# A change to a kernel

A Trainium2 kernel in raw Bass. Each change is traced through the code before it is run; then its result is given, and at the end why.

## The inputs

From the reference program:

~~~python
D_MODEL = 1024
BATCH = 1
SEQ = 256
DEPTH = 2
DEC_BATCH = 8
DEC_SEQ = 8
PAST_LEN = 2048
PAGE_SIZE = 128
N_MIXERS = 2
N_HGRN_LAYERS = (DEPTH + 1) // 2
N_SSM_LAYERS = DEPTH // 2
HGRN_EXPAND = 128
HGRN_HEADS = D_MODEL // HGRN_EXPAND
HGRN_DK = HGRN_EXPAND
HGRN_DV = D_MODEL // HGRN_HEADS
HGRN_FD = HGRN_HEADS * HGRN_DK
HGRN_ID = HGRN_HEADS * HGRN_DV
HGRN_CHUNK = 64
SSM_GROUP = 16
SSM_GROUPS = D_MODEL // SSM_GROUP
SSM_STATE = 64
D_FF = 2816
N_EXPERTS = 8
TOP_K = 2
D_FF_EXPERT = 2816
NORM_EPS = 1e-6
kernel_name = 'hgrn2_s5_hybrid_decoder_step'
~~~

The reference program's inputs, by name, type and shape:

~~~text
x_prompt: float32 [1, 256, 1024]
x_sample: float32 [8, 8, 1024]
state_hgrn: float32 [1, 8, 8, 128, 128]
state_ssm_re: float32 [1, 8, 64, 64]
state_ssm_im: float32 [1, 8, 64, 64]
c_prompt: float32 [1, 1024]
c_sample: float32 [8, 1024]
norm_w: float32 [2, 2, 1024]
ada_w: float32 [2, 1024, 6144]
ada_b: float32 [2, 6144]
hgrn_w_in: float32 [1, 1024, 4096]
hgrn_lb: float32 [1, 1024]
hgrn_gnorm: float32 [1, 128]
hgrn_w_out: float32 [1, 1024, 1024]
ssm_a_re: float32 [1, 64, 64]
ssm_a_im: float32 [1, 64, 64]
ssm_log_dt: float32 [1, 64]
ssm_b_re: float32 [1, 64, 64, 16]
ssm_b_im: float32 [1, 64, 64, 16]
ssm_c_re: float32 [1, 64, 16, 64]
ssm_c_im: float32 [1, 64, 16, 64]
ssm_d: float32 [1, 1024]
ssm_w_glu: float32 [1, 1024, 2048]
ffn_w_in: float32 [1, 1024, 5632]
ffn_w_out: float32 [1, 2816, 1024]
moe_w_router: float32 [1, 1024, 8]
moe_b_router: float32 [1, 8]
moe_w_in: float32 [1, 8, 1024, 5632]
moe_w_out: float32 [1, 8, 2816, 1024]
final_norm_w: float32 [1024]
~~~

## The kernel

This version passes the check below. Parts that the changes do not touch are left out, as marked.

~~~python
from contextlib import ExitStack
import concourse.bass as bass
from concourse import mybir
# ... lines 4 to 9 stand in the diff
P = 128
D = 1024
KT = D // P
NP = 256
NB = 8
NS = 8
T = NP + NB * NS
TT = 3
TOK = [P, P, NB * NS]
NC = 1 + NB
H = 8
BLK = 8
NBLK = P // BLK
FF = 2816
FT = FF // P
NE = 8
GP = 32
# ... lines 27 to 33 stand in the diff
PI_A, PI_B, PI_C = 6.28125, 0.0019350051879882812, 3.0199157e-07
ROUND = 12582912.0
C_ID, C_BEFORE, C_ONE, C_CAUSAL = (128 * i for i in range(4))
# ... lines 37 to 39 left out
C_IOTA = 842
C_W = 970
# ... lines 42 to 48 left out
def trunk(nc, I, outs, prep):
    with ExitStack() as ctx:
        def sb(name, shape, dt=F32):
            return ctx.enter_context(nc.sbuf_tensor(name, shape, dt))
        sems = {}
        def sem(name):
            if name not in sems:
                sems[name] = ctx.enter_context(nc.semaphore(name))
            return sems[name]
        PS = ctx.enter_context(nc.psum_tensor("PS", [P, 8, 512], F32))
        const = sb("const", [P, C_W])
# ... lines 60 to 66 left out
        rstd = sb("rstd", [P, T])
        root = sb("root", [P, T])
        gtmp = sb("gtmp", [P, KT * NB * NS])
        work = sb("work", [P, 1024])
# ... lines 71 to 73 left out
        sT = sb("sT", [P, 19, GP])
        ring = sb("ring", [P, RING, SLAB])
        zero16 = sb("zero16", [P, 512], BF16)
        wr = sb("wr", [P, KT, NE])
        br = sb("br", [1, NE])
# ... lines 79 to 85 stand in the diff
                n *= k
            assert off + n <= AR, (off + n, AR)
            v = arena[0:parts, off:off + n]
            if len(shape) == 1:
                return v
            names = "abcd"[:len(shape)]
            return v.rearrange(f"p ({' '.join(names)}) -> p {' '.join(names)}", **dict(zip(names, shape)))
        ident = const[:, C_ID:C_ID + P]
# ... lines 94 to 124 left out
        W8 = KT * T
        hq, hg, hk, hf, hb = (ar(W8 * i, H, T) for i in range(5))
        hbflat = ar(W8 * 4, W8)
        o0 = 5 * W8
        hv = ar(o0, TT, D)
        hkt = ar(o0 + 3072, TT, D)
# ... lines 131 to 134 left out
        vmask = ar(o0 + 12288, NB, P)
        st0 = ar(o0 + 13312, NB, H, P)
        decp = ar(o0 + 21504, H)
# ... lines 138 to 159 stand in the diff
        def layer_mod(layer, part):
            a = layer * 48 + part * 8
            return mod[:, a:a + 8, :]
# ... lines 163 to 167 left out
        s_fin = s_hout + 4
        s_fout = s_fin + 22
        s_mod2 = s_fout + 16
# ... lines 171 to 186 stand in the diff
                units += [(i, "J", J) for J in (2 * m + 1, 2 * m + 2) if J < NBLK] + [(i, "r", m)]
        tiles = (2, 0, 1)
        unit_end = {i: max(u for u, x in enumerate(units) if x[0] == i) + 1 for i in range(TT)}
        unit_first = {i: min(u for u, x in enumerate(units) if x[0] == i) for i in range(TT)}
# ... lines 191 to 194 left out
        def finals(eng, A, w):
# ... lines 196 to 201 left out
        def rotate(step, tt, dst, src, tmp, w, op_re, op_im, which=(0, 1)):
            gs = slice(2 * w, 2 * w + 2)
            def parts(x):
                s = x[:, :, NP:T].rearrange("p j (b t) -> p j b t", b=NB)
                return [x[:, :, 0:NP], s]
# ... lines 207 to 219 left out
        def _(sp):
            def put(n, src, dst=None, more=0):
                sp.wait_ge(slab_credit, n + 1 + more)
                if dst is None:
                    dst = ring[:, n % RING, :].rearrange("p (k c) -> p k c", k=KT)
                sp.dma_start(dst, src).then_inc(slab_in[n % RING], 16)
            def load(dst, src, name):
                sp.dma_start(dst, src).then_inc(sem(name), 16)
# ... lines 228 to 269 left out
            sp.wait_ge(sem("state1_ready"), 2)
            sp.dma_start(outs[2].rearrange("l b h d e -> d (l b h) e"), st1).then_inc(sem("hgrn_out"), 16)
            sp.wait_ge(sem("state0_new"), H)
            sp.dma_start(outs[5].rearrange("l b h d e -> d (l b h) e"),
                         st0.rearrange("p b h e -> p (b h) e")).then_inc(sem("hgrn_out"), 16)
            sp.wait_ge(sem("hgrn_out"), 32)
            sp.wait_ge(sem("o_ready"), 1)
            load(kept, prep, "ld_kept")
            with sp.Fori(0, 5) as i:
                for j in range(4):
                    col = (j % 2) * FF + (1 + j // 2) * 256
                    put(s_fin + 2 + j, fw[:, :, bass.ds(i * 512 + col, 256)], more=i * 4)
            fo = I["ffn_w_out"].rearrange("l (k p) n -> p (l k) n", p=P)
            with sp.Fori(0, 4) as i:
                for j in range(4):
                    half = j % 2
                    n = s_fout + j
                    put(n, fo[:, half * 11:half * 11 + 11, bass.ds(i * 256 + (j // 2) * P, P)],
                        ring[:, n % RING, 0:11 * P].rearrange("p (k c) -> p k c", k=11), more=i * 4)
            with sp.Fori(0, 4) as i:
                for j in range(4):
                    put(s_mod2 + j, ada[:, KT:2 * KT, bass.ds(i * 1024 + 2048 + j * 256, 256)], more=i * 4)
            gw = I["ssm_w_glu"].rearrange("l (k p) n -> p (l k) n", p=P)
            with sp.Fori(0, 2) as i:
                for j in range(4):
                    put(s_glu + j, gw[:, :, bass.ds(i * 512 + (j % 2) * D + (j // 2) * 256, 256)], more=i * 4)
            sp.wait_ge(sem("fout_ready"), 1)
            for a in range(2):
# ... lines 298 to 323 stand in the diff
            sp.wait_ge(sem("stored"), 32)
            sp.wait_ge(sem("s5_out"), 64)
        @block.tensor
        def _(pe):
            def tr(out, in_, k):
                return pe.matmul(out, in_, ident[0:k, 0:k], start=True, stop=True)
            def arrived(n, more=0):
                pe.wait_ge(slab_in[n % RING], (n // RING + 1) * 16 + more * 16)
            pe.sem_inc(slab_credit, RING - 1)
            pe.wait_ge(sem("ld_const"), 16)
            pe.wait_ge(sem("ld_rows"), 80)
            tr(PS[:, 4, 0:49], rowA, 49)
            tr(PS[:, 4, 64:160], rowB, 96).then_inc(sem("vecs_psum"), 1)
# ... lines 337 to 341 left out
            for i in range(TT):
                for half in range(2):
                    if i == 2:
                        pe.wait_ge(sem("x_turned"), half + 1)
                    for k in range(4):
                        kk = half * 4 + k
# ... lines 348 to 400 left out
            def norm():
# ... lines 402 to 407 left out
                pe.wait_ge(sem("h_ready"), norms[0])
            norm()
            with pe.Fori(0, 3) as s:
                for h in range(H):
                    pe.wait_ge(sem("hin_credit"), s * H + h + 1)
                    if h % 2 == 0:
                        pe.wait_ge(slab_in[h // 2], s * 16 + (s_hin // RING + 1) * 16)
# ... lines 415 to 445 left out
            for u, (i, kind, m) in enumerate(units):
# ... lines 447 to 455 left out
                for h in range(H):
# ... lines 457 to 461 left out
                    else:
                        at = (m * H + h) * nb
# ... lines 464 to 489 left out
                for part in range(H * n // 512):
# ... lines 491 to 493 left out
                    for h in range(part * 512 // n, (part + 1) * 512 // n):
                        at = (h * n) % 512
# ... lines 496 to 554 left out
            pe.wait_ge(sem("mid_ready"), FT)
# ... lines 556 to 608 left out
            pe.wait_ge(sem("z_ready"), 1)
            with pe.Fori(0, 2) as i:
                for pr in range(2):
# ... lines 612 to 614 left out
                    for sub in range(2):
                        pe.wait_ge(sem("glu_credit"), i * 4 + pr * 2 + sub + 1)
                        for m in (1, 0):
                            for k in range(KT):
                                last = pe.matmul(PS[:, 2 * sub + m, 0:T],
                                                 ring[:, (n + m) % RING, k * 256 + sub * P:k * 256 + sub * P + P],
                                                 hT[:, k, :], start=(k == 0), stop=(k == KT - 1))
                                if sub == 0 and m == 1 and k == 0:
# ... lines 623 to 629 stand in the diff
                for k in range(KT):
                    pe.matmul(PS[0:n, 4, 16 * i:16 * i + NE], hT[:, k, i * P:i * P + n], wr[:, k, :],
                              start=(k == 0), stop=False)
                last = pe.matmul(PS[0:n, 4, 16 * i:16 * i + NE], const[0:1, C_ONE:C_ONE + n], br[:],
# ... lines 634 to 636 left out
            for i in range(TT):
                for half in range(2):
                    if g >= 4:
                        pe.wait_ge(sem("htok_read"), g - 3)
                    for k in range(4):
                        last = tr(PS[0:TOK[i], g % 4, k * P:(k + 1) * P], hT[:, half * 4 + k, i * P:i * P + TOK[i]], P)
# ... lines 643 to 645 left out
            for i in range(TT):
                n = TOK[i]
                for m in range(i):
                    pe.matmul(PS[0:n, 5, 16 * i:16 * i + NE], const[:, C_ONE:C_ONE + n], rt[:, 2, m, :],
                              start=(m == 0), stop=False)
                pe.matmul(PS[0:n, 5, 16 * i:16 * i + NE], const[0:n, C_BEFORE:C_BEFORE + n], rt[0:n, 2, i, :],
                          start=(i == 0), stop=True)
            for m in range(TT):
# ... lines 654 to 718 stand in the diff
                for half in range(2):
                    if g >= 4:
                        pe.wait_ge(sem("y_ready"), g - 3)
                    for k in range(4):
                        last = tr(PS[0:TOK[i], g % 4, k * P:(k + 1) * P], hT[:, half * 4 + k, i * P:i * P + TOK[i]], P)
# ... lines 724 to 726 left out
        def _(act):
            A = nc.scalar.activation
            step = Steps(act, sem("act_step"))
            norms = [0]
            def norm():
# ... lines 732 to 736 left out
                A(hT[:], xT[:], ACT.Square).then_inc(sem("squares"), 1)
                act.wait_ge(sem("sum_psum"), norms[0])
                act.wait_ge(sem("eps_ready"), 1)
                A(root[:], PS[:, 7, 0:T], ACT.Sqrt, bias=epst[:, 0:1], scale=1.0 / D).then_inc(sem("root_ready"), 1)
            act.wait_ge(sem("ld_c"), 32)
            A(crow, crow, ACT.Silu).then_inc(sem("silu_c"), 1)
            act.wait_ge(sem("ld_ssm"), 48)
            A(ssr[:, 2, 2:4], ssr[:, 2, 0:2], ACT.Exp).then_inc(sem("dt_ready"), 1)
            act.wait_ge(sem("angles"), 1)
            A(ssr[:, 32, :], ssr[:, 43, :], ACT.Exp).then_inc(sem("mag_ready"), 1)
            A(ssr[:, 16:32, :], ssr[:, 16:32, :], ACT.Sin).then_inc(sem("sines"), 1)
            def mod_copy(q, bank):
# ... lines 749 to 751 left out
                A(modrow[:, q % 2, :], PS[0:NC, bank, :], ACT.Copy).then_inc(sem("mod_rows_read"), 1)
# ... lines 753 to 755 left out
            act.sem_inc(sem("hin_credit"), 4)
            g = 0
            for dst in (hq, hg):
                for h in range(H):
                    act.wait_ge(sem("hin_psum"), g + 1)
                    A(dst[:, h, :], PS[:, g % 4, 0:T], ACT.Silu).then_inc(sem("hin_credit"), 1)
                    g += 1
            act.wait_ge(sem("prep_stored"), 16)
            act.dma_start(st0.rearrange("p b h e -> p (b h) e"),
                          I["state_hgrn"].rearrange("l b h d e -> d (l b h) e")).then_inc(sem("ld_state"), 16)
            for h in range(H):
# ... lines 767 to 769 left out
                A(hf[:, h, :], PS[:, g % 4, 0:T], ACT.Copy).then_inc(sem("hin_credit"), 1)
# ... lines 771 to 779 left out
            A(hb, hb, ACT.Ln, bias=1.0).then_inc(sem("softplus_ready"), 1)
            act.wait_ge(sem("b_ready"), 1)
            A(hf, hb, ACT.Exp).then_inc(sem("expb_ready"), 1)
            A(decp, hb[:, :, NP - 1], ACT.Exp).then_inc(sem("dec_ready"), 1)
            A(decs, hb[:, :, NP + NS - 1::NS], ACT.Exp).then_inc(sem("dec_ready"), 1)
            a = 0
            def decay(ap):
                nonlocal a
                act.wait_ge(sem("args_ready"), a + 1)
                A(ap, ap, ACT.Exp).then_inc(sem("decays_ready"), 1)
                a += 1
            decay(hT[:])
            for u, (i, kind, m) in enumerate(units):
# ... lines 793 to 800 left out
                for part in range(H * n // 512):
                    op = o_part[i] + part
                    act.wait_ge(sem("o_psum"), op + 1)
                    hs = slice(part * 512 // n, (part + 1) * 512 // n)
                    A(hT[:, hs, i * P:i * P + n], PS[:, 4, :].rearrange("p (h t) -> p h t", t=n), ACT.Copy)\
                        .then_inc(sem("o_read"), 1)
                if i == 0:
                    act.wait_ge(sem("state_psum"), 1)
                    A(st1.rearrange("p (c h) e -> p c (h e)", c=2), PS[:, 6:8, :], ACT.Copy).then_inc(sem("state1_ready"), 1)
            act.wait_ge(sem("o_read"), 5)
            A(hbflat, hT[:].rearrange("p h t -> p (h t)"), ACT.Square).then_inc(sem("o_squares"), 1)
# ... lines 812 to 815 left out
            with act.Fori(0, FT // 2) as i:
                for c in range(2):
                    act.wait_ge(sem("gate_psum"), i * 2 + c + 1)
                    A(acts[:, c, :], PS[:, 2 * c, 0:T], ACT.Silu).then_inc(sem("silu_ready"), 1)
            norm()
            NW = GP // 2
            for w in range(NW):
                for j in range(2):
                    for a_ in range(2):
# ... lines 825 to 829 left out
                        A(ub[w % 2][a_][:, j, :], PS[:, g % 4, 0:T], ACT.Copy).then_inc(sem("bu_read"), 1)
# ... lines 831 to 838 left out
            A(fout[:, 2:6, :], PS[:, 7, :].rearrange("p (a n) -> p a n", a=4), ACT.Copy).then_inc(sem("fout_ready"), 1)
            act.wait_ge(sem("y5_read"), KT)
            A(hT[:], hT[:], ACT.Gelu_apprx_tanh).then_inc(sem("z_ready"), 1)
            with act.Fori(0, 4) as i:
                for c in range(2):
                    act.wait_ge(sem("glu_b_psum"), i * 2 + c + 1)
                    A(acts[:, c, :], PS[:, 2 * c + 1, 0:T], ACT.Sigmoid).then_inc(sem("sigmoid_ready"), 1)
            norm()
            g = 0
            for i in range(TT):
                for half in range(2):
                    act.wait_ge(sem("htok_psum"), g + 1)
                    A(htok[0:TOK[i], i, half * 512:half * 512 + 512], PS[0:TOK[i], g % 4, :], ACT.Copy)\
                        .then_inc(sem("htok_read"), 1)
# ... lines 853 to 876 stand in the diff
            V = nc.vector
            step = Steps(dve, sem("dve_step"))
            def tt(out, a, b, op):
                return V.tensor_tensor(out, a, b, op)
            norms = [0]
            def norm(scale_of, shift):
                norms[0] += 1
                n = norms[0]
                if n > 1:
                    dve.wait_ge(sem("h_ready"), n - 1)
# ... lines 887 to 891 left out
                if shift is None:
                    for k in range(KT):
                        last = V.tensor_scalar(hT[:, k, :], hT[:, k, :], scale_of[0][:, k:k + 1], None, ALU.mult)
                    last.then_inc(sem("h_ready"), 1)
# ... lines 896 to 902 left out
                last.then_inc(sem("h_ready"), 1)
            def residual(src, dt, gate, done, sem2=None):
# ... lines 905 to 1093 left out
            dve.sem_inc(sem("x_ready"), 1)
            norm((vecs[:, 8:16], layer_mod(0, 4)), layer_mod(0, 3))
            dve.sem_inc(sem("fin_credit"), 2)
# ... lines 1097 to 1102 left out
            dve.wait_ge(sem("fin_credit"), 2 + FT)
            dve.sem_inc(sem("mid_ready"), FT)
            dve.sem_inc(sem("fout_credit"), 2)
# ... lines 1106 to 1109 left out
            dve.sem_inc(sem("x_ready"), 1)
# ... lines 1111 to 1113 left out
            for w in range(NW):
# ... lines 1115 to 1119 left out
                for a in range(2):
                    first = u[a][:, :, NP::NS]
# ... lines 1122 to 1124 left out
                dve.sem_inc(sem("u_used"), 1)
# ... lines 1126 to 1134 left out
                dve.sem_inc(sem("xs_ready"), 1)
# ... lines 1136 to 1147 left out
            dve.sem_inc(sem("glu_credit"), 2)
# ... lines 1149 to 1152 left out
                    dve.wait_ge(sem("glu_credit"), 2 + dt)
                step(tt(gated[:], acts[:, dt % 2, :], PS[:, 2 * (dt % 2), 0:T], ALU.mult))
                residual(gated[:], dt, layer_mod(1, 2), sem("glu_credit"))
# ... lines 1156 to 1161 stand in the diff
            dve.wait_ge(sem("logits"), 1)
            for i in range(TT):
                last = V.tensor_copy(L[0:TOK[i], i, :], PS[0:TOK[i], 4, 16 * i:16 * i + NE])
            step(last)
            step(V.tensor_scalar(rt[:, 9, 0, :], const[:, C_IOTA:C_IOTA + NE], -1.0, float(NE), ALU.mult, ALU.add))
            rank = bc(rt[:, 9, 0, :], 1, TT)
            def best(out, lg, m, mm):
                step(V.tensor_reduce(rm[:, m, :], lg, AX.X, ALU.max))
                step(tt(t1, lg, bc(rm[:, m, :], 2, NE), ALU.is_equal))
                step(tt(t1, t1, rank, ALU.mult))
                step(V.tensor_reduce(rm[:, mm, :], t1, AX.X, ALU.max))
                step(tt(out, t1, bc(rm[:, mm, :], 2, NE), ALU.is_equal))
# ... lines 1174 to 1178 left out
            tt(rm[:, 4, :], rm[:, 2, :], rm[:, 0, :], ALU.subtract).then_inc(sem("second_less_first"), 1)
# ... lines 1180 to 1184 left out
            step(tt(t2, two_, bc(rm[:, 7, :], 2, NE), ALU.mult))
            step(tt(gate, t1, t2, ALU.add))
            dve.wait_ge(sem("places"), 1)
            for i in range(TT):
                last = V.tensor_copy(place[0:TOK[i], i, :], PS[0:TOK[i], 5, 16 * i:16 * i + NE])
            step(last)
            step(V.scalar_tensor_tensor(place, place, 1.0, chosen, ALU.add, ALU.mult))
            step(V.tensor_scalar(place, place, -1.0, None, ALU.add))
            cnt = rt[0:1, 10, 0, 0:1]
            step(V.tensor_reduce(cnt, PS[0:1, 5, 64:64 + NE], AX.X, ALU.max))
            step(V.tensor_scalar(rt[0:1, 11, 0, 0:1], cnt, float(CAP), None, ALU.is_gt))
            for k in range(2, PASSES):
# ... lines 1197 to 1227 stand in the diff
            dve.sem_inc(sem("x_ready"), 1)
            norm((vecs[:, 32:40], None), None)
            g = 0
            for i in range(TT):
                for half in range(2):
                    dve.wait_ge(sem("y_out_psum"), g + 1)
                    V.tensor_copy(yout[0:TOK[i], i, half * 512:half * 512 + 512], PS[0:TOK[i], g % 4, :])\
# ... lines 1235 to 1237 left out
        def _(pool):
            G = nc.gpsimd
            step = Steps(pool, sem("pool_step"))
            def tt(out, a, b, op):
                return G.tensor_tensor(out, a, b, op)
# ... lines 1243 to 1251 left out
            tt(sv(hT[:]), bc(sv(hb)[:, :, :, NS - 1], 3, NS), sv(hb), ALU.subtract).then_inc(sem("args_ready"), 1)
            for u, (i, kind, m) in enumerate(units):
                n = TOK[i]
                if kind == "J" and m == 1:
# ... lines 1256 to 1258 left out
                    tt(qblk[:, :, BLK:].rearrange("p h (b r) -> p h b r", r=BLK), q,
                       bc(hb[:, :, i * P + BLK - 1:i * P + P - 1:BLK], 3, BLK), ALU.subtract).then_inc(sem("args_ready"), 1)
# ... lines 1261 to 1281 left out
            for k in range(8):
                n = 2 ** k
                for c in range(0, n, 32):
# ... lines 1285 to 1293 left out
                    step(tt(c1, c1, ta, ALU.subtract))
                    step(tt(s1, s1, tb, ALU.add))
            pool.sem_inc(sem("tables_ready"), 1)
            pool.wait_ge(sem("ld_kept"), 16)
            NW = GP // 2
            for w in range(NW):
                u = ub[w % 2]
                pool.wait_ge(sem("bu_read"), 4 * w + 4)
                if w >= 2:
                    pool.wait_ge(sem("xs_used"), w - 1)
# ... lines 1304 to 1309 stand in the diff
    t = np.arange(P)[None, :]
    c[:, C_ID:C_ID + P] = s == t
# ... lines 1312 to 1320 left out
    c[:, C_IOTA:C_IOTA + P] = t
# ... lines 1322 to 1344 left out
~~~

## The check

Each version is built for the chip and then run in the instruction-level simulator with its race detector on. The run must end, and the outputs must be finite and agree with the reference within bounds. A version can fail by a data race, a semaphore race, a deadlock, NaN or inf, wrong values, a read of memory that it has not written, or a refusal by the build. The simulator fills memory that was never written with NaN and refuses most reads of bytes that still belong to an earlier tile.

## Change 1, to the kernel above

~~~diff
--- before.py
+++ after.py
@@ -4,6 +4,7 @@
 F32 = mybir.dt.float32
 I32 = mybir.dt.int32
 BF16 = mybir.dt.bfloat16
+F32R = mybir.dt.float32r
 ALU = mybir.AluOpType
 ACT = mybir.ActivationFunctionType
 AX = mybir.AxisListType
@@ -27,7 +28,8 @@
 EPS = 1e-6
 SLAB = 2048
 RING = 4
-XRING = 12
+XRING = 9
+HRING = 3
 CAP = 112
 PASSES = -(-T // CAP)
 TWO_PI = 6.283185307179586
@@ -79,7 +81,10 @@
         epst = sb("epst", [P, 1])
         npass = sb("npass", [1, 1], I32)
         AR = 34380
-        arena = sb("arena", [P, AR])
+        with nc.sbuf_tensor("arena", [P, AR], F32) as arena:
+            pass
+        NEXACT = 2 * HRING * SLAB + 2 * KT * CAP + 8 * CAP
+        exact = sb("exact", [P, NEXACT], F32R)
         def ar(off, *shape, parts=P):
             n = 1
             for k in shape:
@@ -138,22 +143,31 @@
         decs = ar(o0 + 21512, H, NB)
         mid = ar(0, FT, T)
         midf = ar(0, FT * T)
+        wparts = [exact[:, x * HRING * SLAB:(x + 1) * HRING * SLAB].rearrange("p (r n) -> p r n", r=HRING) for x in range(2)]
+        x0 = 2 * HRING * SLAB
+        hexp = [exact[:, x0 + KT * CAP * x:x0 + KT * CAP * (x + 1)].rearrange("p (k n) -> p k n", k=KT) for x in range(2)]
+        x0 += 2 * KT * CAP
+        emid = [[exact[:, x0 + 2 * CAP * (2 * b + x):x0 + 2 * CAP * (2 * b + x + 1)] for x in range(2)] for b in range(2)]
         NX = XRING - RING
-        xring = ar(0, NX, SLAB)
-        m0 = NX * SLAB
-        htok = ar(m0, TT, D)
-        hexp = ar(m0 + 3072, KT, CAP)
-        m1 = m0 + 3072 + KT * CAP
-        emid = ar(m1, FT, CAP)
-        m2 = m1 + FT * CAP
-        sig = ar(m2, 2, 2 * CAP)
-        pick = ar(m2 + 4 * CAP, TT, CAP)
-        pickg = ar(m2 + 7 * CAP, TT, CAP)
-        pickT = ar(m2 + 10 * CAP, T)
-        yexp = ar(m2 + 10 * CAP + T, D)
-        macc = ar(m2 + 10 * CAP + T + D, KT, T)
-        rt = ar(m2 + 10 * CAP + T + D + W8, 12, TT, NE)
-        rm = ar(m2 + 10 * CAP + T + D + W8 + 12 * TT * NE, 8, TT)
+        xring = ar(NEXACT, NX, SLAB)
+        x0 = NEXACT + NX * SLAB
+        htok = ar(x0, TT, D)
+        x0 += TT * D
+        sig = ar(x0, 2, 256)
+        egated = ar(x0 + 512, 2, 256)
+        x0 += 1024
+        pick = ar(x0, TT, CAP)
+        pickg = ar(x0 + TT * CAP, TT, CAP)
+        x0 += 2 * TT * CAP
+        pickT = ar(x0, T)
+        yexp = ar(x0 + T, D)
+        macc = ar(x0 + T + D, KT, T)
+        x0 += T + D + W8
+        rt = ar(x0, 12, TT, NE)
+        rm = ar(x0 + 12 * TT * NE, 8, TT)
+        x0 += 12 * TT * NE + 8 * TT
+        xplace = ar(x0, NE + 1, TT)
+        xgate = ar(x0 + (NE + 1) * TT, NE + 1, TT)
         yout = htok
         def bc(ap, axis, n):
             return ap.unsqueeze(axis).to_broadcast(list(ap.shape[:axis]) + [n] + list(ap.shape[axis:]))
@@ -171,16 +185,23 @@
         s_glu = s_mod2 + n_mod[2]
         slab_in = [sem(f"slab_in{i}") for i in range(RING)]
         slab_credit = sem("slab_credit")
-        order = [("g", 0), ("u", 0)]
         NST = FT // 2
-        for s in range(1, NST):
-            order += [("g", s), ("u", s), ("o", s - 1)]
-        order += [("o", NST - 1)]
+        order = []
+        for s in range(NST):
+            order += [("g", s), ("u", s)] + ([("o", s - 2)] if s >= 2 else [])
+        order += [("o", NST - 2), ("o", NST - 1)]
         NSL = len(order)
+        assert NSL % HRING == 0
+        uses = [sum(1 for j in range(NSL) if j % XRING == q) for q in range(XRING)]
         eindex = {k: j for j, k in enumerate(order)}
-        uses = [sum(1 for j in range(NSL) if j % XRING == s) for s in range(XRING)]
-        def eslab(slot):
-            return ring[:, slot, :] if slot < RING else xring[:, slot - RING, :]
+        def eslot(j):
+            return (j % NSL) % XRING
+        def eslab(j):
+            return xring[:, eslot(j), :] if eslot(j) < NX else ring[:, eslot(j) - NX, :]
+        def arrivals(j):
+            return (j % NSL) // XRING + 1 + (uses[eslot(j)] if j >= NSL else 0)
+        def f32(ap):
+            return ap.bitcast(F32)
         units = [(2, "r", m) for m in range(BLK)]
         for i in range(2):
             for m in range(BLK):
@@ -298,26 +319,42 @@
                 sp.dma_start(outs[3 + a].rearrange("l b (g u) s -> (l b g) (u s)", u=2), fout[0:GP, a, :]).then_inc(sem("s5_out"), 16)
                 sp.dma_start(outs[6 + a].rearrange("l (i b) (g u) s -> (b g) (l i) (u s)", i=2, u=2),
                              fout[:, 2 + 2 * a:4 + 2 * a, :]).then_inc(sem("s5_out"), 16)
+            wi = I["moe_w_in"].rearrange("l e (k p) n -> p (l e k) n", p=P)
+            wo = I["moe_w_out"].rearrange("l e (k p) n -> p (l e k) n", p=P)
+            def load_slab(j, e):
+                kind, s = order[j % NSL]
+                dst = eslab(j)
+                if kind == "o":
+                    src = wo[:, bass.ds(e * FT + s * 2, 2), :]
+                    dst = dst.rearrange("p (k c) -> p k c", k=2)
+                else:
+                    col = (FF if kind == "u" else 0) + s * 256
+                    src = wi[:, bass.ds(e * KT, KT), col:col + 256]
+                    dst = dst.rearrange("p (k c) -> p k c", k=KT)
+                sp.dma_start(dst, src).then_inc(sem(f"expert_in{eslot(j)}"), 16)
+            sp.wait_ge(sem("s5_out"), 64)
+            sp.wait_ge(sem("z_ready"), 1)
+            for j in range(XRING):
+                if j == NX:
+                    sp.wait_ge(sem("h_ready"), 4)
+                load_slab(j, 0)
             sp.wait_ge(sem("passes_known"), 1)
             n_pass = sp.value_load(npass[0:1, 0:1], min_val=1, max_val=PASSES)
-            wi = I["moe_w_in"].rearrange("l e (k p) n -> p (l e k) n", p=P)
-            wo = I["moe_w_out"].rearrange("l e (k p) n -> p (l e k) n", p=P)
+            def load_expert(it, e, following):
+                for j in range(XRING, NSL + XRING):
+                    former = j - XRING if j < NSL else max(x for x in range(NSL) if eslot(x) == eslot(j))
+                    if order[former][0] == "o":
+                        sp.wait_ge(sem("expert_credit"), it * NSL + former + 4)
+                    else:
+                        sp.wait_ge(sem("rest_ready"), it * NSL + former + 1)
+                    load_slab(j, e if j < NSL else following)
             with sp.Fori(0, n_pass) as ps:
-                with sp.Fori(0, NE) as e:
-                    it = ps * NE + e
-                    for j, (kind, s) in enumerate(order):
-                        former = j - XRING + 1 + NSL if j >= XRING else \
-                            max(x for x in range(NSL) if x % XRING == j) + 1
-                        sp.wait_ge(sem("expert_credit"), it * NSL + former)
-                        dst = eslab(j % XRING)
-                        if kind == "o":
-                            src = wo[:, bass.ds(e * FT + s * 2, 2), :]
-                            dst = dst.rearrange("p (k c) -> p k c", k=2)
-                        else:
-                            col = (FF if kind == "u" else 0) + s * 256
-                            src = wi[:, bass.ds(e * KT, KT), col:col + 256]
-                            dst = dst.rearrange("p (k c) -> p k c", k=KT)
-                        sp.dma_start(dst, src).then_inc(sem(f"expert_in{j % XRING}"), 16)
+                with sp.Fori(0, NE - 1) as e:
+                    load_expert(ps * NE + e, e, e + 1)
+                load_expert(ps * NE + NE - 1, NE - 1, 0)
+            filled = [n_pass * (NE * n * 16) + 16 for n in range(max(uses) + 1)]
+            for j in range(XRING):
+                sp.wait_ge(sem(f"expert_in{j}"), filled[uses[j]])
             sp.wait_ge(sem("y_ready"), 6)
             sp.dma_start(outs[0].rearrange("a (i p) d -> p (a i) d", p=P), yout[:, 0:2, :]).then_inc(sem("stored"), 16)
             sp.dma_start(outs[1].rearrange("b t d -> (b t) d"), yout[0:64, 2, :]).then_inc(sem("stored"), 16)
@@ -623,7 +660,7 @@
                                     last.then_inc(slab_credit, 2)
                             last.then_inc(sem("glu_b_psum" if m else "glu_a_psum"), 1)
             norm()
-            pe.sem_inc(sem("expert_credit"), NSL - 1)
+            pe.sem_inc(sem("expert_credit"), 2)
             pe.wait_ge(sem("ld_router"), 32)
             for i in range(TT):
                 n = TOK[i]
@@ -654,65 +691,94 @@
                 last = pe.matmul(PS[:, 5, 64:64 + NE], const[0:TOK[m], C_ONE:C_ONE + P], rt[0:TOK[m], 2, m, :],
                                  start=(m == 0), stop=(m == TT - 1))
             last.then_inc(sem("places"), 1)
+            def gather():
+                for half in range(2):
+                    for k in range(4):
+                        for i in range(TT):
+                            kk = half * 4 + k
+                            last = pe.matmul(PS[:, 6 + half, k * P:k * P + CAP], htok[0:TOK[i], i, kk * P:(kk + 1) * P],
+                                             pick[0:TOK[i], i, :], start=(i == 0), stop=(i == TT - 1))
+                            if half == 0 and k == 0 and i == 0:
+                                last.then_inc(sem("expert_credit"), 1)
+                    last.then_inc(sem("gather_psum"), 1)
+            def turn_gates():
+                for i in range(TT):
+                    last = tr(PS[0:CAP, 3, i * P:i * P + TOK[i]], pickg[0:TOK[i], i, :], TOK[i])
+                last.then_inc(sem("pickT_psum"), 1)
+            def product(out, a, w, first, end):
+                for m, (x, y) in enumerate(((0, 0), (0, 1), (1, 0))):
+                    last = pe.matmul(out, a[x], w[y], start=first and m == 0, stop=end and m == 2)
+                    if m == 0:
+                        begun = last
+                return begun, last
             pe.wait_ge(sem("htok_read"), 6)
+            pe.wait_ge(sem("pick_ready"), 1)
+            gather()
+            turn_gates()
             pe.wait_ge(sem("passes_known"), 1)
             n_pass = pe.value_load(npass[0:1, 0:1], min_val=1, max_val=PASSES)
             with pe.Fori(0, n_pass) as ps:
                 with pe.Fori(0, NE) as e:
                     it = ps * NE + e
-                    def slab(kind, s):
-                        j = eindex[(kind, s)]
-                        q = j % XRING
-                        pe.wait_ge(sem(f"expert_in{q}"), it * (uses[q] * 16) + (j // XRING + 1) * 16)
-                        return eslab(q)
-                    pe.wait_ge(sem("pick_ready"), it + 1)
-                    for half in range(2):
-                        pe.wait_ge(sem("scatter_read"), it * KT + KT - 1 + half)
-                        for k in range(4):
-                            for i in range(TT):
-                                kk = half * 4 + k
-                                last = pe.matmul(PS[:, 6 + half, k * P:k * P + CAP], htok[0:TOK[i], i, kk * P:(kk + 1) * P],
-                                                 pick[0:TOK[i], i, :], start=(i == 0), stop=(i == TT - 1))
-                        last.then_inc(sem("gather_psum"), 1)
-                    for i in range(TT):
-                        last = tr(PS[0:CAP, 3, i * P:i * P + TOK[i]], pickg[0:TOK[i], i, :], TOK[i])
-                    last.then_inc(sem("pickT_psum"), 1)
+                    def parts(j, lo, hi):
+                        return [w[:, j % HRING, lo:hi] for w in wparts]
+                    def up(m, s):
+                        j = eindex[("gu"[m], s)]
+                        pe.wait_ge(sem("rest_ready"), it * NSL + j + 1)
+                        for k in range(KT):
+                            begun, last = product(PS[0:CAP, s % 2, m * 256:m * 256 + 256],
+                                                  [h[:, k, :] for h in hexp], parts(j, k * 256, k * 256 + 256),
+                                                  k == 0, k == KT - 1)
+                            if k == 0 and j:
+                                begun.then_inc(sem("expert_credit"), 1)
+                        if m:
+                            last.then_inc(sem("eup_psum"), 1)
+                    def turn(s):
+                        pe.wait_ge(sem("gated_ready"), it * NST + s + 1)
+                        if s == 1:
+                            pe.wait_ge(sem("pickT_ready"), it + 1)
+                        if s >= 2:
+                            pe.wait_ge(sem("emid_ready"), it * NST + s - 1)
+                        for c in range(2):
+                            last = tr(PS[:, 2 + s % 2, c * CAP:(c + 1) * CAP], egated[0:CAP, s % 2, c * P:(c + 1) * P], CAP)
+                        last.then_inc(sem("turned_psum"), 1)
+                    def down(s):
+                        j = eindex[("o", s)]
+                        pe.wait_ge(sem("emid_ready"), it * NST + s + 1)
+                        pe.wait_ge(sem("rest_ready"), it * NSL + j + 1)
+                        for c in range(2):
+                            if c:
+                                pe.wait_ge(sem("rest2_ready"), it * NST + s + 1)
+                            for half in range(2):
+                                at = c * D + half * 512
+                                begun, last = product(PS[0:CAP, 4 + half, :], [h[:, c * CAP:(c + 1) * CAP] for h in emid[s % 2]],
+                                                      parts(j, at, at + 512), s == 0 and c == 0, s == NST - 1 and c == 1)
+                                if c == 0 and half == 0:
+                                    begun.then_inc(sem("expert_credit"), 1)
+                        return last
                     pe.wait_ge(sem("hexp_ready"), it * 2 + 2)
-                    def up(s):
-                        w = [slab("g", s), slab("u", s)]
-                        pe.wait_ge(sem("emid_done"), it * NST + (s - 2 + NST if s >= 3 else (10, 11, 9)[s]))
-                        for m in range(2):
-                            for c in range(2):
-                                for k in range(KT):
-                                    last = pe.matmul(PS[:, s % 3, (m * 2 + c) * CAP:(m * 2 + c + 1) * CAP],
-                                                     w[m][:, k * 256 + c * P:k * 256 + c * P + P], hexp[:, k, :],
-                                                     start=(k == 0), stop=(k == KT - 1))
-                                    if c == 0 and k == 0:
-                                        last.then_inc(sem("expert_credit"), 1)
-                        last.then_inc(sem("eup_psum"), 1)
-                    def down(s):
-                        w = slab("o", s)
-                        pe.wait_ge(sem("emid_done"), it * NST + NST + s + 1)
-                        for c in range(2):
-                            for half in range(2):
-                                last = pe.matmul(PS[0:CAP, 4 + half, :], emid[:, 2 * s + c, :],
-                                                 w[:, c * D + half * 512:c * D + half * 512 + 512],
-                                                 start=(s == 0 and c == 0), stop=(s == NST - 1 and c == 1))
-                                if c == 0 and half == 0:
-                                    last.then_inc(sem("expert_credit"), 1)
-                        return last
-                    up(0)
-                    for s in range(1, NST):
-                        up(s)
-                        down(s - 1)
+                    pe.wait_ge(sem("scatter_read"), it * KT + KT)
+                    for s in range(NST):
+                        if s >= 2:
+                            pe.wait_ge(sem("gated_ready"), it * NST + s - 1)
+                        up(0, s)
+                        if s:
+                            turn(s - 1)
+                        up(1, s)
+                        if s >= 2:
+                            down(s - 2)
+                    turn(NST - 1)
+                    down(NST - 2)
                     down(NST - 1).then_inc(sem("y_psum"), 1)
+                    pe.wait_ge(sem("pick_ready"), it + 2)
+                    gather()
                     pe.wait_ge(sem("yexp_ready"), it + 1)
-                    pe.wait_ge(sem("pickT_ready"), it + 1)
                     for dt in range(KT):
                         if dt >= 2:
                             pe.wait_ge(sem("scatter_read"), it * KT + KT + dt - 1)
-                        pe.matmul(PS[:, 6 + dt % 2, 0:T], yexp[0:CAP, dt * P:(dt + 1) * P], pickT[0:CAP, :],
+                        pe.matmul(PS[:, dt % 2, 0:T], yexp[0:CAP, dt * P:(dt + 1) * P], pickT[0:CAP, :],
                                   start=True, stop=True).then_inc(sem("scatter_psum"), 1)
+                    turn_gates()
             norm()
             g = 0
             for i in range(TT):
@@ -853,24 +919,55 @@
                     g += 1
             act.wait_ge(sem("second_less_first"), 1)
             A(rm[:, 5, :], rm[:, 4, :], ACT.Exp).then_inc(sem("second_exp"), 1)
+            def round_slab(it, j):
+                act.wait_ge(sem(f"expert_in{eslot(j)}"), it * (uses[eslot(j)] * 16) + arrivals(j) * 16)
+                act.wait_ge(sem("expert_credit"), it * NSL + j - HRING + 4)
+                A(wparts[0][:, j % HRING, :], eslab(j), ACT.Copy).then_inc(sem("rounded"), 1)
+            def gathered(count):
+                for half in range(2):
+                    act.wait_ge(sem("gather_psum"), count + half)
+                    A(hexp[0][:, half * 4:half * 4 + 4, :],
+                      PS[:, 6 + half, :].rearrange("p (k n) -> p k n", k=4)[:, :, 0:CAP], ACT.Copy)\
+                        .then_inc(sem("hexp_rounded"), 1)
+            def gates(count):
+                act.wait_ge(sem("pickT_psum"), count)
+                A(pickT[0:CAP, :], PS[0:CAP, 3, 0:T], ACT.Copy).then_inc(sem("pickT_ready"), 1)
+            round_slab(0, 0)
+            round_slab(0, 1)
+            gathered(1)
+            gates(1)
             act.wait_ge(sem("passes_known"), 1)
             n_pass = act.value_load(npass[0:1, 0:1], min_val=1, max_val=PASSES)
             with act.Fori(0, n_pass) as ps:
                 with act.Fori(0, NE) as e:
                     it = ps * NE + e
-                    for half in range(2):
-                        act.wait_ge(sem("gather_psum"), it * 2 + half + 1)
-                        A(hexp[:, half * 4:half * 4 + 4, :],
-                          PS[:, 6 + half, :].rearrange("p (k n) -> p k n", k=4)[:, :, 0:CAP], ACT.Copy)\
-                            .then_inc(sem("hexp_ready"), 1)
-                    act.wait_ge(sem("pickT_psum"), it + 1)
-                    A(pickT[0:CAP, :], PS[0:CAP, 3, 0:T], ACT.Copy).then_inc(sem("pickT_ready"), 1)
-                    for s in range(NST):
+                    def gate_act(s):
                         act.wait_ge(sem("eup_psum"), it * NST + s + 1)
-                        A(sig[:, s % 2, :], PS[:, s % 3, 0:2 * CAP], ACT.Silu).then_inc(sem("sig_ready"), 1)
+                        if s >= 2:
+                            act.wait_ge(sem("gated_ready"), it * NST + s - 1)
+                        A(sig[0:CAP, s % 2, :], PS[0:CAP, s % 2, 0:256], ACT.Silu).then_inc(sem("sig_ready"), 1)
+                    def turned(s):
+                        act.wait_ge(sem("turned_psum"), it * NST + s + 1)
+                        A(emid[s % 2][0], PS[:, 2 + s % 2, 0:2 * CAP], ACT.Copy)\
+                            .then_inc(sem("emid_rounded"), 1)
+                    for s in range(1, NST):
+                        round_slab(it, eindex[("g", s)])
+                        gate_act(s - 1)
+                        round_slab(it, eindex[("u", s)])
+                        if s >= 2:
+                            round_slab(it, eindex[("o", s - 2)])
+                        turned(s - 1)
+                    round_slab(it, NSL - 2)
+                    gate_act(NST - 1)
+                    round_slab(it, NSL - 1)
+                    turned(NST - 1)
+                    round_slab(it, NSL)
+                    round_slab(it, NSL + 1)
                     act.wait_ge(sem("y_psum"), it + 1)
                     A(yexp[0:CAP, :].rearrange("p (c n) -> p c n", c=2), PS[0:CAP, 4:6, :], ACT.Copy)\
                         .then_inc(sem("yexp_ready"), 1)
+                    gathered(it * 2 + 3)
+                    gates(it + 2)
             norm()
         @block.vector
         def _(dve):
@@ -1156,6 +1253,7 @@
             dve.wait_ge(sem("glu_credit"), 2 + KT)
             dve.sem_inc(sem("x_ready"), 1)
             norm((vecs[:, 24:32], layer_mod(1, 4)), layer_mod(1, 3))
+            dve.wait_ge(sem("s5_out"), 64)
             step(V.memset(rt, 0.0))
             step(V.memset(macc, 0.0))
             L, one, chosen, gate, place, l2, t1, t2, two_ = (rt[:, r] for r in range(9))
@@ -1197,31 +1295,74 @@
                 step(V.scalar_tensor_tensor(rt[0:1, 11, 0, 0:1], cnt, float(CAP * k), rt[0:1, 11, 0, 0:1], ALU.is_gt, ALU.add))
             V.tensor_scalar(npass[:], rt[0:1, 11, 0, 0:1], 1.0, None, ALU.add).then_inc(sem("passes_known"), 1)
             dve.wait_ge(sem("passes_known"), 1)
-            dve.sem_inc(sem("emid_done"), NST)
+            V.tensor_copy(xplace[:, 0:NE, :], place.rearrange("p i e -> p e i"))
+            V.tensor_copy(xgate[:, 0:NE, :], gate.rearrange("p i e -> p e i"))
+            V.tensor_copy(xgate[:, NE, :], gate[:, :, 0])
+            step(V.tensor_scalar(xplace[:, NE, :], place[:, :, 0], -float(CAP), None, ALU.add))
+            xplacef = xplace.rearrange("p e i -> p (e i)")
+            xgatef = xgate.rearrange("p e i -> p (e i)")
+            def pick_tokens(e):
+                for i in range(TT):
+                    n = TOK[i]
+                    at = bass.ds(e * TT + i, 1)
+                    V.tensor_scalar(pick[0:n, i, :], const[0:n, C_IOTA:C_IOTA + CAP], xplacef[0:n, at], None, ALU.is_equal)
+                    last = V.tensor_scalar(pickg[0:n, i, :], const[0:n, C_IOTA:C_IOTA + CAP], xplacef[0:n, at],
+                                           xgatef[0:n, at], ALU.is_equal, ALU.mult)
+                last.then_inc(sem("pick_ready"), 1)
+            def rest_slab(it, j):
+                dve.wait_ge(sem("rounded"), it * NSL + j + 1)
+                n = D if order[j % NSL][0] == "o" else SLAB
+                tt(wparts[1][:, j % HRING, 0:n], eslab(j)[:, 0:n], f32(wparts[0][:, j % HRING, 0:n]), ALU.subtract)\
+                    .then_inc(sem("rest_ready"), 1)
+            def gathered(count):
+                for half in range(2):
+                    dve.wait_ge(sem("hexp_rounded"), count + half)
+                    hs = slice(half * 4, half * 4 + 4)
+                    tt(hexp[1][:, hs, :], PS[:, 6 + half, :].rearrange("p (k n) -> p k n", k=4)[:, :, 0:CAP],
+                       f32(hexp[0][:, hs, :]), ALU.subtract).then_inc(sem("hexp_ready"), 1)
+            pick_tokens(0)
+            rest_slab(0, 0)
+            gathered(1)
+            rest_slab(0, 1)
             dve.sem_inc(sem("scatter_read"), KT)
+            dve.sem_inc(sem("place_moved"), 1)
             n_pass = dve.value_load(npass[0:1, 0:1], min_val=1, max_val=PASSES)
-            placef = place.rearrange("p i e -> p (i e)")
-            gatef = gate.rearrange("p i e -> p (i e)")
             with dve.Fori(0, n_pass) as ps:
                 with dve.Fori(0, NE) as e:
                     it = ps * NE + e
-                    for i in range(TT):
-                        n = TOK[i]
-                        at = bass.ds(e + i * NE, 1)
-                        V.tensor_scalar(pick[0:n, i, :], const[0:n, C_IOTA:C_IOTA + CAP], placef[0:n, at], None, ALU.is_equal)
-                        last = V.tensor_scalar(pickg[0:n, i, :], const[0:n, C_IOTA:C_IOTA + CAP], placef[0:n, at],
-                                               gatef[0:n, at], ALU.is_equal, ALU.mult)
-                    last.then_inc(sem("pick_ready"), 1)
-                    for s in range(NST):
+                    def gate_mul(s):
                         dve.wait_ge(sem("sig_ready"), it * NST + s + 1)
-                        tt(emid[:, 2 * s:2 * s + 2, :].rearrange("p c n -> p (c n)"), sig[:, s % 2, :],
-                           PS[:, s % 3, 2 * CAP:4 * CAP], ALU.mult).then_inc(sem("emid_done"), 1)
+                        if s >= 2:
+                            dve.wait_ge(sem("turned_psum"), it * NST + s - 1)
+                        tt(egated[0:CAP, s % 2, :], sig[0:CAP, s % 2, :], PS[0:CAP, s % 2, 256:512], ALU.mult)\
+                            .then_inc(sem("gated_ready"), 1)
+                    def turned(s):
+                        dve.wait_ge(sem("emid_rounded"), it * NST + s + 1)
+                        rounded, rest = emid[s % 2]
+                        tt(rest, PS[:, 2 + s % 2, 0:2 * CAP], f32(rounded), ALU.subtract).then_inc(sem("emid_ready"), 1)
+                    for s in range(1, NST):
+                        rest_slab(it, eindex[("g", s)])
+                        gate_mul(s - 1)
+                        rest_slab(it, eindex[("u", s)])
+                        if s >= 2:
+                            rest_slab(it, eindex[("o", s - 2)])
+                        turned(s - 1)
+                    rest_slab(it, NSL - 2)
+                    gate_mul(NST - 1)
+                    rest_slab(it, NSL - 1)
+                    turned(NST - 1)
+                    dve.wait_ge(sem("place_moved"), it + 1)
+                    pick_tokens(e + 1)
+                    dve.wait_ge(sem("pick_ready"), it + 2)
+                    at = bass.ds((e + 1) * TT, TT)
+                    V.tensor_scalar(xplacef[:, at], xplacef[:, at], -float(CAP), None, ALU.add).then_inc(sem("place_moved"), 1)
+                    rest_slab(it, NSL)
+                    rest_slab(it, NSL + 1)
+                    gathered(it * 2 + 3)
                     for dt in range(KT):
                         dve.wait_ge(sem("scatter_psum"), it * KT + dt + 1)
-                        tt(macc[:, dt, :], macc[:, dt, :], PS[:, 6 + dt % 2, 0:T], ALU.add).then_inc(sem("scatter_read"), 1)
+                        tt(macc[:, dt, :], macc[:, dt, :], PS[:, dt % 2, 0:T], ALU.add).then_inc(sem("scatter_read"), 1)
                     dve.wait_ge(sem("scatter_read"), it * KT + 2 * KT)
-                V.tensor_scalar(placef, placef, -float(CAP), None, ALU.add).then_inc(sem("pass_done"), 1)
-                dve.wait_ge(sem("pass_done"), ps + 1)
             for dt in range(KT):
                 last = residual(macc[:, dt, :], dt, layer_mod(1, 5), sem("x_macc"))
             dve.wait_ge(sem("x_macc"), KT)
@@ -1304,6 +1445,17 @@
                     pool.wait_ge(sem("fin_states"), w - 1)
                 rotate(step, tt, vb[w % 2], u, wp, w, ALU.add, ALU.subtract, (0,))
                 pool.sem_inc(sem("v_ready"), 1)
+            pool.wait_ge(sem("passes_known"), 1)
+            n_pass = pool.value_load(npass[0:1, 0:1], min_val=1, max_val=PASSES)
+            with pool.Fori(0, n_pass) as ps:
+                with pool.Fori(0, NE) as e:
+                    it = ps * NE + e
+                    for s in range(NST):
+                        j = eindex[("o", s)]
+                        pool.wait_ge(sem("rounded"), it * NSL + j + 1)
+                        tt(wparts[1][:, j % HRING, D:2 * D], eslab(j)[:, D:2 * D], f32(wparts[0][:, j % HRING, D:2 * D]),
+                           ALU.subtract)\
+                            .then_inc(sem("rest2_ready"), 1)
 def constants(np):
     c = np.zeros((P, C_W), np.float32)
     s = np.arange(P)[:, None]
~~~

### Trace

1. Hunks in order.
 - Constants: F32R; XRING 12→9, HRING=3.
 - Allocation: `arena` is entered and closed at once, then `exact` (F32R, NEXACT words).
 - Layout: wparts, hexp, emid in `exact`; xring, htok, sig, egated, pick, pickT, yexp, macc, rt, rm, xplace, xgate in `arena` above it.
 - Slab order: o trails by two; eslot/eslab/arrivals.
 - SP: prefetch of 9 slabs, load_expert, final `filled` waits.
 - PE: expert_credit starts at 2; gather, turn_gates, three-term product, up/turn/down; scatter moves to banks 0/1.
 - ACT: round_slab, gathered, gates, gate_act, turned.
 - DVE: s5_out wait; xplace/xgate; rest_slab, gate_mul, turned, pick_tokens.
 - Pool: second half of each o slab, rest2_ready.

2. Space. NEXACT = 12288+1792+896 = 14976. NX = 9-4 = 5, so xring ends at 25216, htok 28288, sig and egated 29312, picks 29984, pickT and yexp 31328, macc 33888, rt 34176, rm 34200, xplace 34227, xgate 34254. AR is 34380, so the assert holds. `exact` is meant to take the address that `arena` gave back. The first 14976 arena words are then reached only through `exact` in this phase. Arena words above them are not reserved after the `pass`; any `sb` call in the omitted lines after it would alias them. None is printed.

3. Slab numbers. g0=0, u0=1, g1=2, u1=3, and for s≥2 g=3s-2, u=3s-1; o(s)=3s+6 for s≤8, o9=31, o10=32. NSL=33. Slots 0..5 are used 4 times, 6..8 three times. PE consumes g(s), u(s), o(s-2), then o9, o10: the same order. ACT rounds 2,3,4,5,6,...,30,31,32,33,34 after prologue 0,1; DVE does the same. Counts `it * NSL + j + 1` match.

4. Is wparts overwritten while PE reads it? Credit begins at 2, and the prologue gather makes 3. `if k == 0 and j` adds one per j≥1, down adds the others: 32 per trip, and the loop's gather adds the 33rd. After slab j begins, credit is 3+33it+j. `it * NSL + j - HRING + 4` is 33it+j+1, meaning slab j-2 has begun, so slab j-3 is finished, since the Trainium skill (TensorE page) states matmuls complete in order. j=3 needs 4: slab 1 begun. j=33 needs slab 31 begun, so slab 30 (slot 0) is done. Next trip's j=2 needs the gather begun, after o10. Closed.

5. Raw ring. An `o` former waits credit former+4, so the next slab has begun; that slab follows down, which waited rest_ready and rest2_ready, so ACT, DVE and Pool have finished reading. A g/u former waits rest_ready, after ACT's read and DVE's full-width read. For j=33..38 the former is 27..32; for 39..41, 24..26. Former 32 needs 36+33it, the gather. Arrival counts: prologue one per slot, then uses per expert; `arrivals` adds uses for j≥NSL. `filled` is 16+n_pass*8*n*16. Closed. A slot's semaphore has one DMA in flight.

6. Prefetch over live data? xring waits s5_out 64 (four DMAs of 16) and z_ready, behind the last y5 read. Ring slots 5..8 wait h_ready 4, after the last GLU slab. wparts writes follow expert_in, hence s5_out. ACT's htok writes (25216..28288) do not visibly wait for s5_out: does `fout` lie there? Its placement is in omitted lines. In the old layout macc and rt covered 25280..28128 with no such wait, and rm followed at 28128..28152, so only small margins are new. No conflict is shown.

7. PSUM, first trips. up(·,0) writes bank 0 after htok_read 6, behind ACT's last htok read of it. up(0,2) waits gated_ready 1, so bank 0 has been read by ACT and then DVE. The second half's start flag clears written bits in the bank, but the gate half is already complete and its data stay. turn(s) uses bank 2+s%2; s≥2 waits emid_ready s-1, both readers done. turn(1) on bank 3 waits pickT_ready it+1, behind the gate copy. Banks 4/5 accumulate over s alone; the next down is behind yexp_ready.

8. End of trip. Scatter on banks 0/1 follows gated_ready 11; dt=2 waits 8it+9, so dt 0 was read. Gather on 6/7 follows hexp_ready of the earlier gather. ACT reads bank 6, then 7, while DVE takes each after hexp_rounded, so no two share a bank. turn_gates rewrites bank 3 after down(9) waited emid_ready 10, so turn(9) was read. Then pickT is overwritten only after pickT_psum, behind all scatters.

9. SBUF pairs. emid[0] is rewritten after turn(2), which PE issues after down(0); turn(10) comes after down(8). sig waits gated_ready s-1; egated waits turned_psum s-1; across trips both close through turn(10) and emid_rounded 11. pick is rewritten after hexp_rounded of the prior gather, pickg after turn(1)'s pickT_ready.

10. Does the graph stall? g1 needs credit 3: present. turn(0) needs gate_mul(0), after g1: present. u1 needs slab 1 begun, j=4 slab 2 begun, j=6 slab 4 begun: all issued earlier on PE. At the end, round 33 needs down(9), which needs turned(9) and rest 31: earlier in both streams. Round 34 needs down(10), whose turned(10) precedes DVE's rest 33. gathered on ACT needs pick_ready it+2, set by DVE after turned(10). No cycle.

11. Values. xplace columns 1..7 are used, then lowered by CAP; column 8 begins at place0-CAP and serves expert 0 of the next pass. place_moved (1 at first) and pick_ready it+2 order the read against the write. The last trip's extra gather is finite. High·high, high·low, low·high keep nearly full precision.

12. Legality. Pool touches only SBUF. DVE subtracts have one PSUM input at most, 4-byte outputs. The operands of the `product` matmuls are both F32R, outputs 112×256 or 112×512 within a bank. The Trainium skill does not say whether a Pool F32R output has a further restriction.

13. Forecast: a pass. The riskiest access is ACT's reuse of a three-slot wparts entry, closed by the credit wait `it * NSL + j - HRING + 4`. The remaining doubts are the freed arena under `exact`, F32R acceptance, and the unseen place of `fout`.

Verdict before the run: it passes the check (chance of passing: 77 in 100).

### Result

The version passed the check.

## Why change 1 passed

A near version failed with a data race:

~~~text
RaceCondition: Single-core race (core 0)
WRITE(arena) without proper synchronization with prior op READ(arena) that updates s5_out to 64, but this WRITE only waited on s5_out >= 0. The prior op is SDMA packets on HWDGE queue of SP (qSPDynamicHW) engines 0,1,2,3,4,5,6,7,8,9,10,11,12,13,14,15 (#141 on engine 0).
Prior Instruction I-398 :  SP DMACopy out=[dt.float32@out_7_set:[[128, 128], [16384, 2], [1, 128]]] in=[dt.float32@arena_set+33792:[[34380, 128], [128, 2], [1, 128]]] queue=qSPDynamicHW mode=Copy oob_is_err=True cce_op=AluOpType.bypass single_packet=False ant_dge_precooked=True  update:S[s5_out]+=16
[cut]
~~~

From that version to this one:

~~~diff
--- before.py
+++ after.py
@@ -344,7 +344,8 @@
                 for j in range(XRING, NSL + XRING):
                     former = j - XRING if j < NSL else max(x for x in range(NSL) if eslot(x) == eslot(j))
-                    sp.wait_ge(sem("rest_ready"), it * NSL + former + 1)
                     if order[former][0] == "o":
-                        sp.wait_ge(sem("rest2_ready"), it * NST + order[former][1] + 1)
+                        sp.wait_ge(sem("expert_credit"), it * NSL + former + 4)
+                    else:
+                        sp.wait_ge(sem("rest_ready"), it * NSL + former + 1)
                     load_slab(j, e if j < NSL else following)
             with sp.Fori(0, n_pass) as ps:
@@ -1253,4 +1254,5 @@
             dve.sem_inc(sem("x_ready"), 1)
             norm((vecs[:, 24:32], layer_mod(1, 4)), layer_mod(1, 3))
+            dve.wait_ge(sem("s5_out"), 64)
             step(V.memset(rt, 0.0))
             step(V.memset(macc, 0.0))
~~~

The message fixes the place. Its read is the fourth S5 store, `fout[:,4:6,:]`, at arena word 33792 with 256 words, so `fout` rows 0 to 5 span 33280 to 34048. The new layout puts `macc` at 31328 to 33888 and `rt` at 33888 to 34176, both over `fout`. The first DVE write there is `step(V.memset(rt, 0.0))`; it is likely the cut-off writer.

In the near version nothing made DVE wait for the stores: the message says the write "only waited on s5_out >= 0", while the read brings `s5_out` to 64. Here `dve.wait_ge(sem("s5_out"), 64)` precedes both memsets, and four stores of 16 make 64. The Trainium skill (DMA page) gives the rule that the data has landed only at the full count.

The starting kernel needed no such wait: `macc` lay at 25280 to 27840 and `rt` at 27840 to 28128, below `fout`.

The other differing hunk changes how SP waits before reusing an o slab, from `rest2_ready` plus `rest_ready` to `expert_credit`. The message does not concern it.

The trace in hindsight. The forecast was right. Step 6 came nearest the deciding place: it asked whether `fout` meets `htok`, but it never tested `rt` and `macc`, which do overlap it, nor tied the added DVE wait, which step 1 only lists, to that overlap, which it closes. It rested on the omitted placement; the message now puts `fout` at 33280 to 34048, so `htok` at 25216 to 28288 is clear of it. The h_ready 4 claim in step 6 also rests on partly omitted norms. The pass settles, for the check, the freed arena under `exact` and the F32R operands; a chip run is not run.

To carry over. When a layout change moves buffers within a shared arena, list which earlier tenant each new range covers and check that the first writer of each waits for the tenant's outgoing DMAs at their full count.
